# A change to a kernel

A Trainium2 kernel in raw Bass for eight cores. Each change is traced through the code before it is run; then its result is given, and at the end why.

## The inputs

From the reference program:

~~~python
D_MODEL = 4096
BATCH = 1
SEQ = 8192
DEPTH = 1
HEAD_DIM = 128
N_Q_HEADS = D_MODEL // HEAD_DIM
N_KV_HEADS = max(N_Q_HEADS // 4, 1)
GROUP = N_Q_HEADS // N_KV_HEADS
ATTN_WIDTH = N_Q_HEADS * HEAD_DIM
KV_WIDTH = N_KV_HEADS * HEAD_DIM
WINDOW = 128
BLOCK = 128
ROPE_THETA = 500000.0
ROT_DIM = HEAD_DIM // 4
CONV_WIDTH = D_MODEL
CONV_K = 3
RMS_EPS = 1e-6
Q_END = ATTN_WIDTH
K_END = Q_END + KV_WIDTH
V_END = K_END + KV_WIDTH
AG_END = V_END + ATTN_WIDTH
CB_END = AG_END + CONV_WIDTH
CC_END = CB_END + CONV_WIDTH
CX_END = CC_END + CONV_WIDTH
CG_END = CX_END + CONV_WIDTH
MA_END = CG_END + D_MODEL
MB_END = MA_END + D_MODEL
IN_COLS = MB_END
kernel_name = "hybrid_gated_swa_shortconv_encoder"
def setup_inputs(seed: int = 0) -> dict:
    key = jax.random.key(seed)
    ks = jax.random.split(key, 12)
    f32 = jnp.float32
    x = jax.random.normal(ks[0], (BATCH, SEQ, D_MODEL), f32)
    norm_pre = 1.0 + 0.05 * jax.random.normal(ks[1], (DEPTH, D_MODEL), f32)
    w_in = jax.random.normal(ks[2], (DEPTH, D_MODEL, IN_COLS), f32) * D_MODEL ** -0.5
    b_merge = 0.1 * jax.random.normal(ks[3], (DEPTH, 2 * D_MODEL), f32)
    attn_sink = 0.5 * jax.random.normal(ks[4], (DEPTH, N_Q_HEADS), f32)
    conv_w = jax.random.normal(ks[5], (DEPTH, CONV_K, CONV_WIDTH), f32) * CONV_K ** -0.5
    conv_b = 0.05 * jax.random.normal(ks[6], (DEPTH, CONV_WIDTH), f32)
    w_attn_out = jax.random.normal(ks[7], (DEPTH, ATTN_WIDTH, D_MODEL), f32) * ATTN_WIDTH ** -0.5
    w_conv_out = jax.random.normal(ks[8], (DEPTH, CONV_WIDTH, D_MODEL), f32) * CONV_WIDTH ** -0.5
    w_out = jax.random.normal(ks[9], (DEPTH, D_MODEL, D_MODEL), f32) * D_MODEL ** -0.5
    norm_post = 1.0 + 0.05 * jax.random.normal(ks[10], (DEPTH, D_MODEL), f32)
    return {"x": x, "norm_pre": norm_pre, "w_in": w_in, "b_merge": b_merge,
            "attn_sink": attn_sink, "conv_w": conv_w, "conv_b": conv_b,
            "w_attn_out": w_attn_out, "w_conv_out": w_conv_out, "w_out": w_out,
            "norm_post": norm_post}
~~~

## The kernel

This version passes the check below. Parts that the changes do not touch are left out, as marked.

~~~python
import numpy as np
import ml_dtypes
from contextlib import ExitStack
import concourse.bass as bass
import concourse.mybir as mybir
from concourse.bass_utils import run_bass_kernel_spmd
F32 = mybir.dt.float32
BF16 = mybir.dt.bfloat16
AF = mybir.ActivationFunctionType
ALU = mybir.AluOpType
AX = mybir.AxisListType
D = 4096
S = 8192
NCORES = 8
TOK = S // NCORES
EXT = TOK + 256
KC = D // 128
HD = 128
NQH = 32
NKVH = 8
EPS = 1e-6
SCALE = HD ** -0.5
NSLOT = 4
T_Q = 0
T_K = 32
T_V = 40
T_AG = 48
# ... lines 28 to 31 left out
T_MA = 208
T_MB = 240
N_IN = 272
SB_CONST = 16512
SB_RING = SB_CONST + 6144
SB_X = SB_RING + NSLOT * 8192
SB_R = SB_X + KC * EXT * 2
SB_R2 = SB_R + KC * TOK * 2
SB_END = 229344
# ... lines 41 to 49 left out
        self.es = es
        self.esem = {e: Sem(es.enter_context(nc.semaphore("sq_" + e))) for e in COMPUTE}
        self.waited = {e: {} for e in ENGS}
        self.ops = {e: [] for e in ENGS}
    def new_sem(self, name):
        return Sem(self.es.enter_context(self.nc.semaphore(name)))
# ... lines 56 to 66 left out
    def op(self, eng, fn, waits=(), signal=True):
        w = self._waits(eng, waits)
        inc = None
        ticket = None
        if signal:
            s = self.esem[eng]
            s.count += 1
            inc = (s.h, 1)
            ticket = (s, s.count)
        self.ops[eng].append((fn, w, inc))
        return ticket
    def dma(self, eng, out, in_, dsem, waits=()):
        w = self._waits(eng, waits)
        dsem.count += 16
        self.ops[eng].append((lambda e: e.dma_start(out=out, in_=in_), w, (dsem.h, 16)))
        return (dsem, dsem.count)
    def wait_only(self, eng, waits):
        w = self._waits(eng, waits)
        if w:
            self.ops[eng].append((None, w, None))
    def done(self, *engs):
        return [(self.esem[e], self.esem[e].count) for e in engs if self.esem[e].count]
# ... lines 89 to 115 left out
class Ring:
    def __init__(self, cx, slots):
        self.cx = cx
        self.slots = slots
        self.lds = {e: [cx.new_sem("wld_%s%d" % (e, i)) for i in range(len(slots))] for e in ("pool", "sp")}
        self.free = [None] * len(slots)
        self.n = 0
    def load(self, src, eng="pool", waits=()):
        i = self.n % len(self.slots)
        self.n += 1
        t = self.cx.dma(eng, self.slots[i][:], src, self.lds[eng][i], waits=[self.free[i]] + list(waits))
        return i, t
def fl(*ts):
    o = []
    for t in ts:
        if isinstance(t, list):
            o.extend(fl(*t))
        elif t is not None:
            o.append(t)
    return o
def build_nc():
    nc = bass.Bass("TRN2", target_bir_lowering=False)
    din = lambda name, shape, dt=F32: nc.dram_tensor(name, shape, dt, kind="ExternalInput").ap()
    x_ext = din("x_ext", [EXT, D])
    w_in = din("w_in", [N_IN, 128, D])
    w_a = din("w_a", [KC, 128, D])
    w_b = din("w_b", [KC, 128, D])
    w_o = din("w_o", [KC, 128, D])
    bm_d = din("bm", [128, 64])
    sink_d = din("sinkb", [128, NQH])
    convw_d = din("convw", [128, 3 * KC])
    convb_d = din("convb", [128, KC])
# ... lines 148 to 160 stand in the diff
    wo_bf = dscr("wo_bf", [KC, 128, D], BF16)
    with ExitStack() as es:
        cx = Ctx(nc, es)
        at = lambda name, shape, dt, off: nc.alloc_sbuf_tensor_at(name, shape, dt, offset=off)
        cur = [SB_CONST]
        def const(name, shape, dt):
            n = shape[1] * (4 if dt == F32 else 2)
            t = at(name, shape, dt, cur[0])
            cur[0] += (n + 31) // 32 * 32
            assert cur[0] <= SB_RING
# ... lines 171 to 183 stand in the diff
        def region(base):
            pos = [base]
            def take(name, shape, dt):
                n = (4 if dt == F32 else 2)
                for s_ in shape[1:]:
                    n *= s_
                t = at(name, shape, dt, pos[0])
                pos[0] += (n + 31) // 32 * 32
                assert pos[0] <= SB_END, name
                return t
# ... lines 194 to 207 stand in the diff
        mas = [cx.new_sem("mas%d" % i) for i in range(2)]
        wsem = cx.new_sem("wocast")
        osem = [cx.new_sem("ost%d" % i) for i in range(8)]
        xrs = [cx.new_sem("xr%d" % i) for i in range(3)]
        hT = at("hT", [128, KC, EXT], BF16, SB_X)
        OWN2 = [(128, 512), (640, 512)]
# ... lines 214 to 216 left out
        def proj(src, rhs_fn, chunks, inter=None, every=4, kc_waits=None):
            si, lt = ring.load(src)
            wt = ring.slots[si][:].rearrange("p (k c) -> p k c", c=128)
            ticket = None
            for kc in range(KC):
                for ci, (tok0, n, bi) in enumerate(chunks):
                    waits = []
                    if kc == 0:
                        waits = fl(lt, bfree[bi])
                    if kc_waits is not None and ci == 0 and kc in kc_waits:
                        waits = waits + list(kc_waits[kc])
                    lastm = kc == KC - 1 and ci == len(chunks) - 1
                    fn = (lambda e, o=banks[bi][:, 0:n], l=wt[:, kc, :], r=rhs_fn(kc, tok0, n), s=(kc == 0), p=(kc == KC - 1):
                          e.matmul(o, l, r, start=s, stop=p))
                    ticket = cx.op("pe", fn, waits=waits, signal=lastm)
                if inter is not None and kc % every == every - 1 and kc != KC - 1:
                    next(inter, None)
            ring.free[si] = ticket
            return ticket
        P = region(SB_R)
        xt = [P("xt%d" % i, [128, D], F32) for i in range(2)]
        hnb = [P("hnb%d" % i, [128, D], BF16) for i in range(2)]
        junk = P("junk0", [128, D], BF16)
# ... lines 240 to 246 stand in the diff
        hn_free = [None, None]
        bbf = [banks[i][:].bitcast(BF16) for i in range(8)]
        junk_free = None
        for t in range(10):
            b = t % 2
            lt = cx.dma("sp", xt[b][:], x_ext[t * 128:(t + 1) * 128, :], xsem[b], waits=fl(xt_free[b]))
            t_sq = cx.op("act", lambda e, b=b, t=t: e.activation(junk[:], xt[b][:], AF.Square, accum_out=st[:, t:t + 1]),
                         waits=fl(lt, junk_free))
            junk_free = t_sq
            t1 = cx.op("dve", lambda e, t=t: e.tensor_scalar(st[:, 10 + t:11 + t], st[:, t:t + 1], 1.0 / D, EPS,
                                                              ALU.mult, ALU.add), waits=[t_sq])
            t2 = cx.op("act", lambda e, t=t: e.activation(st[:, 20 + t:21 + t], st[:, 10 + t:11 + t], AF.Sqrt),
                       waits=[t1])
            t3 = cx.op("dve", lambda e, t=t: e.reciprocal(st[:, 30 + t:31 + t], st[:, 20 + t:21 + t]), waits=[t2])
            t4 = cx.op("dve", lambda e, b=b, t=t: e.scalar_tensor_tensor(
                hnb[b][:], xt[b][:], st[:, 30 + t:31 + t], gbc[:], ALU.mult, ALU.mult),
                waits=fl(t3, lt, tgb, hn_free[b]))
            xt_free[b] = [t4, t_sq]
            tp = None
            for g in range(4):
                bi = b * 4 + g
                for i in range(8):
                    kc = g * 8 + i
                    tp = cx.op("pe", lambda e, bi=bi, i=i, b=b, kc=kc: e.transpose(
                        bbf[bi][:, i * 128:(i + 1) * 128], hnb[b][:, kc * 128:(kc + 1) * 128], identb[:]),
                        waits=fl(t4, ct, bfree[bi]) if i == 0 else (), signal=(i == 7))
                src = bbf[bi][:, :].rearrange("p (k d) -> p k d", d=128)
                dst = hT[:, g * 8:(g + 1) * 8, t * 128:(t + 1) * 128]
                if g % 2 == 0:
                    ev = cx.op("act", lambda e, src=src, dst=dst: e.activation(dst, src, AF.Copy), waits=[tp])
                else:
                    ev = cx.op("dve", lambda e, src=src, dst=dst: e.tensor_copy(dst, src), waits=[tp])
# ... lines 279 to 534 stand in the diff
        for q in range(8):
            lds.append(cx.dma("sp", agT[:, q * 4:(q + 1) * 4, :], ag_sp[q * 4:(q + 1) * 4].rearrange("j p t -> p j t"),
                              ldq[q], waits=fence))
        rhs_ag = lambda kc, tok0, n: agT[:, kc, tok0:tok0 + n]
        gA_ready = [None, None]
# ... lines 540 to 542 left out
        def emit_LA(j):
            pb = pair()
            tL = proj(w_in[T_MA + j], rhs_h, [(tok0, n, pb[i]) for i, (tok0, n) in enumerate(OWN2)])
            for i in range(2):
                ea = cx.op("act", lambda e, i=i, j=j, pb=pb: e.activation(
                    gA[j % 2][:, i * 512:(i + 1) * 512], banks[pb[i]][:, :], AF.Sigmoid, bias=bm[:, j:j + 1]),
                    waits=fl(tL, gA_free[j % 2]))
                bfree[pb[i]] = [ea]
            gA_ready[j % 2] = ea
        def emit_YA(j):
# ... lines 553 to 555 left out
            for i in range(2):
                vm = cx.op("dve", lambda e, i=i, j=j, pa=pa: e.tensor_tensor(
# ... lines 558 to 571 left out
        P = region(SB_R2)
# ... lines 573 to 578 left out
        fence = cx.done("act", "dve") + ma_spill[-2:]
        cx.wait_only("act", fence)
        cx.wait_only("dve", fence)
        PA = (0, 1, 2)
# ... lines 583 to 588 left out
        for c in range(KC):
# ... lines 590 to 601 left out
            a0 = cx.op("act", lambda e, c=c: e.activation(c0t[:], u[:, 1:1025], AF.Identity, bias=convb[:, c:c + 1],
                                                          scale=convw[:, KC + c:KC + c + 1]), waits=fl(ed, c2_free))
            v1 = cx.op("dve", lambda e, c=c: e.scalar_tensor_tensor(c0t[:], u[:, 0:1024], convw[:, c:c + 1], c0t[:],
                                                                     ALU.mult, ALU.add), waits=fl(a0, ed))
            v2 = cx.op("dve", lambda e, c=c: e.scalar_tensor_tensor(c2t[:], u[:, 2:1026],
                                                                     convw[:, 2 * KC + c:2 * KC + c + 1], c0t[:],
                                                                     ALU.mult, ALU.add), waits=fl(v1, tB_free))
            u_free = v2
            tBk = proj(w_in[T_CB + c], rhs_h, [(tok0, n, PA[i]) for i, (tok0, n) in enumerate(OWN2)])
            for i in range(2):
                vb = cx.op("dve", lambda e, i=i: e.tensor_tensor(tB[:, i * 512:(i + 1) * 512], banks[PA[i]][:, :],
# ... lines 613 to 617 left out
            for i in range(2):
                eg = cx.op("act", lambda e, i=i: e.activation(sgc[:, i * 512:(i + 1) * 512], banks[PB[i]][:, :],
                                                               AF.Silu), waits=fl(tG, tB_free))
                bfree[PB[i]] = [eg]
            tB_free = cx.op("dve", lambda e, c=c: e.tensor_tensor(cbT[:, c, :], tB[:], sgc[:], ALU.mult),
                            waits=fl(eg, vb))
# ... lines 624 to 645 stand in the diff
        tYb = P("tYb", [128, TOK], F32)
        rhs_cb = lambda kc, tok0, n: cbT[:, kc, tok0:tok0 + n]
        gld_free = [cb_done, cb_done]
        mld_free = [h_done, h_done]
        tYb_free = None
        m_done = None
        for j in range(KC):
            jb = j % 2
            pa = pair()
            lg = cx.dma("sp", gld[jb][:], gb_sp[j], gbs[jb], waits=fl(gb_spill[j], gld_free[jb]))
            lm = cx.dma("sp", mld[jb][:], ma_sp[j], mas[jb], waits=fl(ma_spill[j], mld_free[jb]))
            tY = proj(w_b[j], rhs_cb, [(tok0, n, pa[i]) for i, (tok0, n) in enumerate(OWNL)],
                      kc_waits={0: [cb_done]} if j == 0 else None)
            for i in range(2):
                vm = cx.op("dve", lambda e, i=i, jb=jb, pa=pa: e.tensor_tensor(
# ... lines 661 to 670 left out
        P = region(SB_R)
# ... lines 672 to 686 left out
        for half in range(2):
            for c in range(8):
# ... lines 689 to 763 left out
                else:
# ... lines 765 to 767 left out
                    ev = [evac(t) for t in range(4)]
# ... lines 769 to 772 left out
        cx.wait_only("sp", stores)
        cx.wait_only("pool", stores)
        cx.run()
        return nc
def _tiles(w, n):
    r, c = w.shape
    return np.ascontiguousarray(w.reshape(r // 128, 128, c // n, n).transpose(2, 1, 0, 3)).reshape(c // n, 128, r // 128 * n)
# ... lines 780 to 786 stand in the diff
    bm = np.ascontiguousarray(np.asarray(b_merge, f32).reshape(64, 128).T)
    sinkb = np.ascontiguousarray(np.broadcast_to(np.asarray(attn_sink, f32).reshape(1, NQH), (128, NQH)))
    cw = np.asarray(conv_w, f32).reshape(3, KC, 128)
    convw = np.ascontiguousarray(cw.transpose(2, 0, 1).reshape(128, 3 * KC))
    convb = np.ascontiguousarray(np.asarray(conv_b, f32).reshape(KC, 128).T)
# ... lines 792 to 808 stand in the diff
    xpad[128:128 + S] = x2
    in_maps = []
    for c in range(NCORES):
        pos = (np.arange(EXT, dtype=np.int64) + c * TOK - 128)
        posf = np.clip(pos, 0, S - 1).astype(f32)
# ... lines 814 to 829 stand in the diff
    in_maps = _host_prep(x, norm_pre, w_in, b_merge, attn_sink, conv_w, conv_b, w_attn_out, w_conv_out, w_out,
                         norm_post)
    nc = build_nc()
    res = run_bass_kernel_spmd(nc, in_maps, core_ids=list(range(NCORES)))
    outs = [np.asarray(r["out"], dtype=np.float32) for r in res.results]
    return np.concatenate(outs, axis=0).reshape(1, S, D)
~~~

## The check

Each version is built for the chip and then run in the instruction-level simulator with its race detector on. The run must end, and the outputs must be finite and agree with the reference within bounds. A version can fail by a data race, a semaphore race, a deadlock, NaN or inf, wrong values, a read of memory that it has not written, or a refusal by the build. The simulator fills memory that was never written with NaN and refuses most reads of bytes that still belong to an earlier tile. The race detector takes semaphore waits and drains, with what follows from them, as order. Queue order serves between TensorE's matmuls and transposes, except in the row-tile case below; on another engine it does not order a compute instruction's write after an earlier compute instruction's read, whatever the distance. It also counts as data races, when nothing orders them, two engines on one PSUM bank and 32-partition quadrant, reads included; two matmuls from different row tiles of one tiling mode into one bank and quadrant; and two Pool instructions in which different Q7 cores both read or both write the same 16 partitions, the cores being counted from each operand's start partition. A wait on an engine's compute instruction covers its earlier compute instructions. Most reads of SBUF or PSUM bytes last written under another tensor's name are refused, padding included.

## Change 1, to the kernel above

~~~diff
--- before.py
+++ after.py
@@ -148,13 +148,12 @@
     gpost_d = din("gpost", [128, D])
     gprebc_d = din("gprebc", [128, D])
     identb_d = din("identb", [128, 128], BF16)
-    onesb_d = din("onesb", [128, 128], BF16)
-    masks_d = din("masks", [128, 4 * 128], BF16)
-    rm_d = din("rmat", [128, 128])
-    cos_d = din("cosT", [32, EXT])
-    sin_d = din("sinT", [32, EXT])
+    masks_d = din("masks", [128, 3 * 512], BF16)
+    cos_d = din("cosT", [48, EXT])
+    sin_d = din("sinT", [48, EXT])
     out_d = nc.dram_tensor("out", [TOK, D], F32, kind="ExternalOutput").ap()
     dscr = lambda name, shape, dt: nc.dram_tensor(name, shape, dt, kind="Internal").ap()
+    sg_sp = dscr("sg_sp", [KC, 128, TOK], F32)
     ag_sp = dscr("ag_sp", [KC, 128, TOK], BF16)
     ma_sp = dscr("ma_sp", [KC, 128, TOK], F32)
     gb_sp = dscr("gb_sp", [KC, 128, TOK], F32)
@@ -171,13 +170,11 @@
             return t
         bm = const("bm_s", [128, 64], F32)
         sinkb = const("sink_s", [128, NQH], F32)
-        esink = const("esink_s", [128, NQH], F32)
         convw = const("convw_s", [128, 3 * KC], F32)
         convb = const("convb_s", [128, KC], F32)
         identb = const("identb_s", [128, 128], BF16)
-        onesb = const("onesb_s", [128, 128], BF16)
-        masks = const("masks_s", [128, 512], BF16)
-        rmat = const("rmat_s", [128, 128], F32)
+        sinks = const("sinks_s", [128, NQH], F32)
+        masks = const("masks_s", [128, 3 * 512], BF16)
         ssq = const("ssq_s", [128, 64], F32)
         rso = const("rso_s", [128, 32], F32)
         st = const("st_s", [128, 40], F32)
@@ -194,14 +191,16 @@
             return take
         slots = [at("wr%d" % i, [128, D], BF16, SB_RING + i * 8192) for i in range(NSLOT)]
         ring = Ring(cx, slots)
-        banks = [es.enter_context(nc.psum_tensor("bank%d" % i, [128, 512], F32)) for i in range(8)]
+        ps = es.enter_context(nc.psum_tensor("ps", [128, 4096], F32))
+        banks = [ps[:, i * 512:(i + 1) * 512] for i in range(8)]
         bfree = [[] for _ in range(8)]
         csem = cx.new_sem("const")
         xsem = [cx.new_sem("xld%d" % i) for i in range(2)]
         gsem = cx.new_sem("gprel")
         gsem2 = cx.new_sem("gpostl")
         tsem = cx.new_sem("tabs")
-        ksem = cx.new_sem("kswap")
+        sgs = [cx.new_sem("sgs%d" % i) for i in range(2)]
+        ags = [cx.new_sem("ags%d" % i) for i in range(2)]
         ldq = [cx.new_sem("ldq%d" % i) for i in range(8)]
         spl = [cx.new_sem("spl%d" % i) for i in range(2)]
         gbs = [cx.new_sem("gbs%d" % i) for i in range(2)]
@@ -240,7 +239,7 @@
         gbc = P("gbc", [128, D], F32)
         ct = None
         for (s_t, d_t) in [(bm, bm_d), (sinkb, sink_d), (convw, convw_d), (convb, convb_d), (identb, identb_d),
-                           (onesb, onesb_d), (masks, masks_d), (rmat, rm_d)]:
+                           (masks, masks_d)]:
             ct = cx.dma("sp", s_t[:], d_t, csem)
         tgb = cx.dma("sp", gbc[:], gprebc_d, gsem)
         xt_free = [None, None]
@@ -279,256 +278,273 @@
                 bfree[bi] = [ev]
             hn_free[b] = tp
         cx.wait_only("pe", fl(bfree))
-        P = region(SB_R)
-        kT = P("kT", [128, NKVH, EXT], BF16)
-        vtok = P("vtok", [128, 10, 1024], BF16)
-        cosT = P("cosT_s", [32, EXT], F32)
-        sinS = P("sinS_s", [32, EXT], F32)
-        att_base = SB_R + 2 * 20480 + 2 * EXT * 4
-        P = region(att_base)
-        k32 = P("k32", [32, EXT], F32)
-        ksw = P("ksw", [32, EXT], F32)
-        kt1 = P("kt1", [32, EXT], F32)
-        kt2 = P("kt2", [32, EXT], F32)
-        vT_sb = [P("vTsb%d" % i, [128, EXT], BF16) for i in range(2)]
-        fence = cx.done("pe", "act", "dve")
-        tc1 = cx.dma("sp", cosT[:], cos_d, tsem, waits=fence)
-        tc2 = cx.dma("sp", sinS[:], sin_d, tsem, waits=fence)
-        cx.wait_only("act", cx.done("dve"))
-        cx.wait_only("dve", cx.done("act"))
-        sets = [(0, 1, 2), (3, 4, 5)]
-        CH3 = [(0, 512), (512, 512), (1024, 256)]
-        pending = None
-        k_post = None
-        vsb_free = [None, None]
-        for ti in range(16):
-            isk = ti < 8
-            g = ti % 8
-            bs = sets[ti % 2]
-            tk = proj(w_in[(T_K if isk else T_V) + g], rhs_h, [(tok0, n, bs[i]) for i, (tok0, n) in enumerate(CH3)])
-            if pending is not None:
-                pending()
-                pending = None
-            if isk:
-                for i, (tok0, n) in enumerate(CH3):
-                    ea = cx.op("act", lambda e, g=g, i=i, tok0=tok0, n=n, bs=bs: e.activation(
-                        kT[:, g, tok0:tok0 + n], banks[bs[i]][:, 0:n], AF.Copy), waits=[tk])
-                    ed = cx.op("act", lambda e, i=i, tok0=tok0, n=n, bs=bs: e.activation(
-                        k32[0:32, tok0:tok0 + n], banks[bs[i]][0:32, 0:n], AF.Copy), waits=fl(tk, k_post))
-                    bfree[bs[i]] = [ed]
-                d1 = cx.dma("sp", ksw[0:16, :], k32[16:32, :], ksem, waits=fl(ed, k_post))
-                d2 = cx.dma("sp", ksw[16:32, :], k32[0:16, :], ksem, waits=fl(ed, k_post))
-                o1 = cx.op("dve", lambda e: e.tensor_tensor(kt1[:], k32[:], cosT[:], ALU.mult),
-                           waits=fl(ed, tc1, tc2, k_post))
-                o2 = cx.op("dve", lambda e: e.tensor_tensor(kt2[:], ksw[:], sinS[:], ALU.mult),
-                           waits=fl(d1, d2, tc2, k_post))
-                k_post = cx.op("dve", lambda e, g=g: e.tensor_tensor(kT[0:32, g, :], kt1[:], kt2[:], ALU.add),
-                               waits=[o1, o2, ea])
-            else:
-                vb = ti % 2
-                for i, (tok0, n) in enumerate(CH3):
-                    ea = cx.op("act", lambda e, vb=vb, i=i, tok0=tok0, n=n, bs=bs: e.activation(
-                        vT_sb[vb][:, tok0:tok0 + n], banks[bs[i]][:, 0:n], AF.Copy), waits=fl(tk, vsb_free[vb]))
-                    bfree[bs[i]] = [ea]
-                def post(g=g, vb=vb, ea=ea):
-                    for t in range(10):
-                        bi = 6 + t // 5
-                        tpt = cx.op("pe", lambda e, bi=bi, t=t, vb=vb: e.transpose(
-                            bbf[bi][:, (t % 5) * 128:(t % 5 + 1) * 128], vT_sb[vb][:, t * 128:(t + 1) * 128], identb[:]),
-                            waits=fl(ea, bfree[bi]) if t % 5 == 0 else (), signal=(t % 5 == 4))
-                        if t % 5 == 4:
-                            c1 = cx.op("dve", lambda e, g=g, bi=bi, t=t: e.tensor_copy(
-                                vtok[:, t - 4:t + 1, g * 128:(g + 1) * 128],
-                                bbf[bi][:, 0:640].rearrange("p (t d) -> p t d", d=128)), waits=[tpt])
-                            bfree[bi] = [c1]
-                    vsb_free[vb] = tpt
-                pending = post
-        pending()
-        P = region(att_base)
-        qT = [P("qT%d" % i, [128, TOK], BF16) for i in range(2)]
-        q32 = P("q32", [128, TOK], F32)
-        qsw = P("qsw", [32, TOK], F32)
-        sg = [P("sg%d" % i, [128, TOK], F32) for i in range(2)]
-        pT = [P("pT%d" % i, [128, 384], BF16) for i in range(3)]
-        sgt = P("sgt", [128, TOK], F32)
-        rden = P("rden", [128, 512], F32)
-        agf = P("agf", [128, 512], F32)
-        agout = [P("agout%d" % i, [128, TOK], BF16) for i in range(2)]
-        cx.wait_only("act", cx.done("dve", "pe"))
-        cx.wait_only("dve", cx.done("act", "pe"))
-        t_es = cx.op("act", lambda e: e.activation(esink[:], sinkb[:], AF.Exp), waits=[ct])
-        A = (0, 1)
-        B = (2, 3)
-        A_free = fl(bfree[0], bfree[1])
-        B_free = fl(bfree[2], bfree[3])
-        q_ready = [None, None]
-        q_free = [None, None]
-        sg_ready = [None, None]
-        sg_free = [None, None]
-        sgt_free = None
-        rot_free = None
-        s_free = [fl(bfree[4]), fl(bfree[5])]
-        pT_free = [None, None, None]
-        acc_free = fl(bfree[6], bfree[7])
-        ag_free = [None, None]
-        cnt = {"s": 0, "p": 0}
-        ag_spill = []
-        rden_free = None
-        agf_free = None
-        def attention(h):
-            nonlocal acc_free, rden_free, agf_free
-            g = h // 4
-            hb = h % 2
-            last_s = None
-            for hf in range(2):
-                tiles = list(range(4 * hf, 4 * hf + 6))
-                info = {}
-                def emit_S(t):
-                    nonlocal last_s
-                    n_lo = max(t - 2, 4 * hf)
-                    n_hi = min(t, 4 * hf + 3)
-                    N = (n_hi - n_lo + 1) * 128
-                    si = cnt["s"] % 2
-                    cnt["s"] += 1
-                    pi = cnt["p"] % 3
-                    cnt["p"] += 1
-                    sb_ = banks[4 + si]
-                    mlist = []
-                    for n in range(n_lo, n_hi + 1):
-                        mi = None
-                        if n == t:
-                            mi = 0 if t == 0 else 1
-                        elif n == t - 2:
-                            mi = 3 if t == 9 else 2
-                        if mi is not None:
-                            mlist.append(((n - n_lo) * 128, mi))
-                    ts = cx.op("pe", lambda e, sb_=sb_, t=t, n_lo=n_lo, N=N: e.matmul(
-                        sb_[:, 0:N], kT[:, g, t * 128:(t + 1) * 128], qT[hb][:, n_lo * 128:n_lo * 128 + N],
-                        start=True, stop=True), waits=fl(q_ready[hb], s_free[si]), signal=(len(mlist) == 0))
-                    for k_, (off, mi) in enumerate(mlist):
-                        lastm = (k_ == len(mlist) - 1)
-                        ts = cx.op("pe", lambda e, sb_=sb_, off=off, mi=mi: e.matmul(
-                            sb_[:, off:off + 128], identb[:], masks[:, mi * 128:(mi + 1) * 128],
-                            start=False, stop=True, skip_group_check=True), signal=lastm)
-                    last_s = ts
-                    te = cx.op("act", lambda e, sb_=sb_, pi=pi, N=N: e.activation(
-                        pT[pi][:, 0:N], sb_[:, 0:N], AF.Exp, scale=SCALE), waits=fl(ts, pT_free[pi], t_es))
-                    s_free[si] = [te]
-                    info[t] = (pi, n_lo, N, te)
-                def emit_PV(t):
-                    pi, n_lo, N, te = info[t]
-                    c0 = (n_lo - 4 * hf) * 128
-                    first = (t == tiles[0])
-                    cx.op("pe", lambda e, t=t, pi=pi, c0=c0, N=N, first=first: e.matmul(
-                        banks[6][:, c0:c0 + N], vtok[:, t, g * 128:(g + 1) * 128], pT[pi][:, 0:N],
-                        start=first, stop=True, skip_group_check=True),
-                        waits=fl(te, acc_free if first else None), signal=False)
-                    td = cx.op("pe", lambda e, pi=pi, c0=c0, N=N, first=first: e.matmul(
-                        banks[7][:, c0:c0 + N], onesb[:], pT[pi][:, 0:N],
-                        start=first, stop=True, skip_group_check=True), signal=True)
-                    pT_free[pi] = td
-                    return td
-                emit_S(tiles[0])
-                yield
-                td = None
-                for i, t in enumerate(tiles):
-                    if i + 1 < len(tiles):
-                        emit_S(tiles[i + 1])
-                    td = emit_PV(t)
-                    yield
-                e1 = cx.op("act", lambda e, h=h: e.activation(rden[:], banks[7][:], AF.Ln, bias=esink[:, h:h + 1]),
-                           waits=fl(td, t_es, rden_free))
-                e2 = cx.op("act", lambda e: e.activation(rden[:], rden[:], AF.Exp, scale=-1.0), waits=[e1])
-                e3 = cx.op("dve", lambda e: e.tensor_tensor(agf[:], banks[6][:], rden[:], ALU.mult),
-                           waits=fl(e2, td, agf_free))
-                e4 = cx.op("dve", lambda e, hf=hf, hb=hb: e.tensor_tensor(
-                    agout[hb][:, hf * 512:(hf + 1) * 512], agf[:], sg[hb][:, hf * 512:(hf + 1) * 512],
-                    ALU.mult), waits=fl(e3, sg_ready[hb], ag_free[hb]))
-                acc_free = [e3, e1]
-                rden_free = e3
-                agf_free = e4
-            q_free[hb] = last_s
-            sg_free[hb] = e4
-            dsp = cx.dma("sp", ag_sp[h], agout[hb][:], spl[hb], waits=[e4])
-            ag_free[hb] = dsp
-            ag_spill.append(dsp)
-        for h in range(NQH + 1):
-            gen = attention(h - 1) if h >= 1 else None
-            if h < NQH:
-                hb = h % 2
-                bfree[0] = bfree[1] = fl(A_free)
-                tq = proj(w_in[T_Q + h], rhs_h, [(tok0, n, A[i]) for i, (tok0, n) in enumerate(OWN2)], inter=gen)
-                for i in range(2):
-                    ea = cx.op("act", lambda e, hb=hb, i=i: e.activation(
-                        qT[hb][:, i * 512:(i + 1) * 512], banks[A[i]][:, :], AF.Copy), waits=fl(tq, q_free[hb]))
-                    ed = cx.op("act", lambda e, i=i: e.activation(
-                        q32[:, i * 512:(i + 1) * 512], banks[A[i]][:, :], AF.Copy), waits=fl(tq, rot_free))
-                def rot_hook(hb=hb, ea=ea, ed=ed):
-                    nonlocal A_free, rot_free
-                    for i in range(2):
-                        tr = cx.op("pe", lambda e, i=i: e.matmul(
-                            banks[A[i]][:, :], rmat[:], q32[:, i * 512:(i + 1) * 512], start=True, stop=True),
-                            waits=fl(ea, ed, ct), signal=(i == 1))
-                    for i in range(2):
-                        ev = cx.op("act", lambda e, i=i: e.activation(
-                            qsw[:, i * 512:(i + 1) * 512], banks[A[i]][0:32, :], AF.Copy), waits=fl(tr, rot_free))
-                    o1 = cx.op("dve", lambda e: e.tensor_tensor(q32[0:32, :], q32[0:32, :], cosT[:, 128:128 + TOK],
-                                                                ALU.mult), waits=fl(tr, ed, rot_free))
-                    o2 = cx.op("dve", lambda e: e.tensor_tensor(qsw[:], qsw[:], sinS[:, 128:128 + TOK], ALU.mult),
-                               waits=fl(ev, rot_free))
-                    o3 = cx.op("dve", lambda e, hb=hb: e.tensor_tensor(qT[hb][0:32, :], q32[0:32, :], qsw[:], ALU.add),
-                               waits=fl(o1, o2, ea, q_free[hb]))
-                    rot_free = o3
-                    A_free = [ea, ed, ev]
-                    q_ready[hb] = [o3, ea]
-                A_free = [ea, ed]
-                q_ready[hb] = None
-                def g_inter(gen=gen, hook=rot_hook):
-                    step = 0
-                    fin = gen is None
-                    while True:
-                        if step == 1:
-                            hook()
-                        if not fin:
-                            try:
-                                next(gen)
-                            except StopIteration:
-                                fin = True
-                        step += 1
-                        yield
-                bfree[2] = bfree[3] = fl(B_free)
-                tg = proj(w_in[T_AG + h], rhs_h, [(tok0, n, B[i]) for i, (tok0, n) in enumerate(OWN2)],
-                          inter=g_inter())
-                for i in range(2):
-                    a1 = cx.op("act", lambda e, i=i: e.activation(
-                        sgt[:, i * 512:(i + 1) * 512], banks[B[i]][:, :], AF.Exp, scale=-1.0), waits=fl(tg, sgt_free))
-                    a2 = cx.op("act", lambda e, i=i: e.activation(
-                        sgt[:, i * 512:(i + 1) * 512], sgt[:, i * 512:(i + 1) * 512], AF.Ln, bias=1.0), waits=[a1])
-                    ea = cx.op("act", lambda e, i=i: e.activation(
-                        sgt[:, i * 512:(i + 1) * 512], sgt[:, i * 512:(i + 1) * 512], AF.Exp, scale=-1.0), waits=[a2])
-                    eb = cx.op("dve", lambda e, hb=hb, i=i: e.tensor_tensor(
-                        sg[hb][:, i * 512:(i + 1) * 512], banks[B[i]][:, :], sgt[:, i * 512:(i + 1) * 512],
-                        ALU.mult), waits=fl(ea, sg_free[hb]))
-                sgt_free = eb
-                B_free = [ea, eb]
-                sg_ready[hb] = eb
-            if gen is not None:
-                for _ in gen:
-                    pass
-        bfree[0] = bfree[1] = fl(A_free)
-        bfree[2] = bfree[3] = fl(B_free)
-        bfree[4], bfree[5] = s_free
-        bfree[6] = bfree[7] = fl(acc_free)
         np_ = [0]
         def pair():
             p = PAIRS[np_[0] % 4]
             np_[0] += 1
             return p
+        sgst = [at("sgst%d" % i, [128, TOK], F32, SB_END - 8224 + i * 4096) for i in range(2)]
+        sgst_free = [None, None]
+        sg_spill = []
+        for h in range(NQH):
+            pb = pair()
+            tg = proj(w_in[T_AG + h], rhs_h, [(tok0, n, pb[i]) for i, (tok0, n) in enumerate(OWN2)])
+            for i in range(2):
+                ea = cx.op("act", lambda e, h=h, i=i, pb=pb: e.activation(
+                    sgst[h % 2][:, i * 512:(i + 1) * 512], banks[pb[i]][:, :], AF.Silu), waits=fl(tg, sgst_free[h % 2]))
+                bfree[pb[i]] = [ea]
+            sgst_free[h % 2] = cx.dma("sp", sg_sp[h], sgst[h % 2][:], spl[h % 2], waits=[ea])
+            sg_spill.append(sgst_free[h % 2])
+        P = region(SB_R)
+        cosT = P("cosT_s", [48, EXT], F32)
+        sinT = P("sinT_s", [48, EXT], F32)
+        kT = [P("kT%d" % i, [128, EXT], BF16) for i in range(2)]
+        vtok = [P("vtok%d" % i, [128, 10, 128], BF16) for i in range(2)]
+        qT = [P("qT%d" % i, [128, 4, TOK], BF16) for i in range(2)]
+        rt = P("rt", [48, TOK], F32)
+        rsw = P("rsw", [48, TOK], F32)
+        pr = [P("pr%d" % i, [128, 385], F32) for i in range(4)]
+        pb16 = [P("pb%d" % i, [128, 384], BF16) for i in range(6)]
+        pT = [P("pT%d" % i, [128, 768], BF16) for i in range(2)]
+        sgl = [P("sgl%d" % i, [128, 4, 512], F32) for i in range(2)]
+        ago = [P("ago%d" % i, [128, 4, 512], BF16) for i in range(2)]
+        nm = P("nm", [128, 8], F32)
+        den = P("den", [128, 8], F32)
+        rden = P("rden", [128, 8], F32)
+        fence = cx.done("pe", "act", "dve") + sg_spill[-2:]
+        tc1 = cx.dma("sp", cosT[:], cos_d, tsem, waits=fence)
+        tc2 = cx.dma("sp", sinT[:], sin_d, tsem, waits=fence)
+        cx.wait_only("act", fence)
+        cx.wait_only("dve", fence)
+        t_sk = cx.op("dve", lambda e: e.tensor_scalar(sinks[:], sinkb[:], 1.0 / SCALE, None, ALU.mult), waits=[ct])
+        s2 = ps[:, 4 * 512:6 * 512].rearrange("p (b n) -> p b n", n=512)
+        sS = [None, None]
+        t_rz = cx.op("dve", lambda e: e.memset(rsw[0:32, :], 0.0))
+        k_free = [None, None]
+        v_free = [None, None]
+        q_free = [None, None]
+        k_ready = [None, None]
+        v_ready = [None, None]
+        q_ready = [None, None]
+        rot_free = t_rz
+        pr_free = [None] * 4
+        pb_free = [None] * 6
+        pT_free = [None, None]
+        sgl_free = [None, None]
+        sgl_ready = [None, None]
+        ago_free = [None, None]
+        ag_spill = []
+        def rotary(psrc, n, off, tab, dst, waits):
+            nonlocal rot_free
+            v = rt[:, off:off + n]
+            w1 = rsw[:, off:off + n]
+            cs, sn = tab(cosT), tab(sinT)
+            sh = (lambda a: a.rearrange("p (a b) -> p a b", b=128)) if len(psrc.shape) == 3 else (lambda a: a)
+            o1 = cx.op("dve", lambda e: e.tensor_tensor(sh(w1)[0:16], psrc[32:48], sn[32:48], ALU.mult),
+                       waits=fl(waits, rot_free, tc1, tc2))
+            o2 = cx.op("dve", lambda e: e.tensor_tensor(sh(w1)[32:48], psrc[0:16], sn[0:16], ALU.mult),
+                       waits=fl(waits, rot_free))
+            o3 = cx.op("dve", lambda e: e.tensor_tensor(sh(v), psrc[0:48], cs[0:48], ALU.mult),
+                       waits=fl(waits, rot_free))
+            o4 = cx.op("dve", lambda e: e.tensor_tensor(dst, sh(v), sh(w1), ALU.add), waits=[o1, o2, o3])
+            rot_free = o4
+            return o3, o4
+        ext_mid = lambda t: t[:, 128:128 + TOK]
+        halo = lambda t: t.rearrange("p (a b) -> p a b", b=128)[:, 0::9, :]
+        def unit_S(u):
+            g, n, hp = u // 16, (u % 16) // 2, u % 2
+            gb = g % 2
+            if u % 16 == 0:
+                sS[0] = cx.op("dve", lambda e, g=g: e.tensor_copy(
+                    s2[:, :, 385:386], sinks[:, 4 * g:4 * g + 2].rearrange("p (a b) -> p a b", b=1)),
+                    waits=fl(bfree[4], bfree[5], t_sk))
+                sS[1] = cx.op("dve", lambda e, g=g: e.tensor_copy(
+                    s2[:, :, 0:1], sinks[:, 4 * g + 2:4 * g + 4].rearrange("p (a b) -> p a b", b=1)),
+                    waits=fl(bfree[4], bfree[5], t_sk))
+            if n % 4 == 0 and hp == 0:
+                th = n // 4
+                sgl_ready[th] = cx.dma("sp", sgl[th][:], sg_sp[4 * g:4 * g + 4, :, th * 512:(th + 1) * 512]
+                                       .rearrange("h p t -> p h t"), sgs[th], waits=fl(sgl_free[th], sg_spill[-2:], t_rz))
+            for i in range(2):
+                hl = hp * 2 + i
+                ts = cx.op("pe", lambda e, i=i, hl=hl, n=n, gb=gb: e.matmul(
+                    banks[4 + i][:, 1:385], qT[gb][:, hl, n * 128:(n + 1) * 128], kT[gb][:, n * 128:n * 128 + 384],
+                    start=True, stop=True), waits=fl(k_ready[gb], q_ready[gb], bfree[4 + i], sS))
+            if u % 16 == 15:
+                k_free[gb] = ts
+                q_free[gb] = ts
+            mi = 0 if n == 0 else (2 if n == 7 else 1)
+            uc = (u % 4) * 2
+            lo = 1 - hp
+            edges = s2[:, :, 1:385].rearrange("p b (k n) -> p b k n", n=128)[:, :, 0::2, :]
+            m1 = cx.op("dve", lambda e, mi=mi: e.tensor_tensor(
+                edges, edges, masks[:, mi * 512:(mi + 1) * 512].rearrange("p (b k n) -> p b k n", b=2, k=2), ALU.add),
+                waits=[ts])
+            m2 = cx.op("dve", lambda e, lo=lo, uc=uc: e.reduce_max(nm[:, uc:uc + 2], s2[:, :, lo:lo + 385], AX.X, negate=True),
+                       waits=[m1])
+            m3 = cx.op("dve", lambda e, uc=uc: e.tensor_scalar(nm[:, uc:uc + 2], nm[:, uc:uc + 2], SCALE, None, ALU.mult),
+                       waits=[m2])
+            te = []
+            for i in range(2):
+                hl = hp * 2 + i
+                te.append(cx.op("act", lambda e, i=i, hl=hl, uc=uc, lo=lo: e.activation(
+                    pr[hl][:], banks[4 + i][:, lo:lo + 385], AF.Exp, bias=nm[:, uc + i:uc + i + 1], scale=SCALE,
+                    accum_out=den[:, uc + i:uc + i + 1]), waits=fl(m3, pr_free[hl])))
+                bfree[4 + i] = [te[i]]
+            rd = cx.op("dve", lambda e, uc=uc: e.reciprocal(rden[:, uc:uc + 2], den[:, uc:uc + 2]), waits=fl(te))
+            for i in range(2):
+                hl = hp * 2 + i
+                bi = (u % 3) * 2 + i
+                sc = cx.op("act", lambda e, i=i, hl=hl, bi=bi, uc=uc, hp=hp: e.activation(
+                    pb16[bi][:], pr[hl][:, hp:hp + 384], AF.Copy, scale=rden[:, uc + i:uc + i + 1]),
+                    waits=fl(rd, te[i], pb_free[bi]))
+                pr_free[hl] = sc
+            p_ready[u] = sc
+        def unit_T(u):
+            for k in range(3):
+                for i in range(2):
+                    bi = (u % 3) * 2 + i
+                    tt = cx.op("pe", lambda e, k=k, i=i, bi=bi: e.transpose(
+                        bbf[6][:, k * 256 + i * 128:k * 256 + (i + 1) * 128], pb16[bi][:, k * 128:(k + 1) * 128],
+                        identb[:]), waits=fl(p_ready[u], bfree[6]) if k + i == 0 else (), signal=(k == 2 and i == 1))
+            pb_free[(u % 3) * 2] = pb_free[(u % 3) * 2 + 1] = tt
+            ev = cx.op("act", lambda e, b=u % 2: e.activation(pT[b][:], bbf[6][:, 0:768], AF.Copy),
+                       waits=fl(tt, pT_free[u % 2]))
+            bfree[6] = [ev]
+            pT_ready[u] = ev
+        def unit_V(u):
+            g, n, hp = u // 16, (u % 16) // 2, u % 2
+            gb = g % 2
+            c0 = hp * 256
+            for k in range(3):
+                tv = cx.op("pe", lambda e, k=k, n=n, gb=gb, c0=c0, b=u % 2: e.matmul(
+                    banks[7][:, c0:c0 + 256], vtok[gb][:, n + k, :], pT[b][:, k * 256:(k + 1) * 256],
+                    start=(k == 0), stop=(k == 2)),
+                    waits=fl(v_ready[gb], pT_ready[u], bfree[7]) if k == 0 else (), signal=(k == 2))
+            pT_free[u % 2] = tv
+            if u % 16 == 15:
+                v_free[gb] = tv
+            th, nn = n // 4, n % 4
+            av = cx.op("dve", lambda e, hp=hp, th=th, nn=nn, c0=c0: e.tensor_tensor(
+                ago[th][:, hp * 2:hp * 2 + 2, nn * 128:(nn + 1) * 128],
+                banks[7][:, c0:c0 + 256].rearrange("p (a b) -> p a b", b=128),
+                sgl[th][:, hp * 2:hp * 2 + 2, nn * 128:(nn + 1) * 128], ALU.mult),
+                waits=fl(tv, sgl_ready[th], ago_free[th]))
+            bfree[7] = [av]
+            if nn == 3 and hp == 1:
+                sgl_free[th] = av
+                ago_free[th] = cx.dma("sp", ag_sp[4 * g:4 * g + 4, :, th * 512:(th + 1) * 512].rearrange("h p t -> p h t"),
+                                      ago[th][:], ags[th], waits=[av])
+                ag_spill.append(ago_free[th])
+        p_ready = {}
+        pT_ready = {}
+        def attention():
+            for s in range(18 * NKVH + 8):
+                for fn, back in ((unit_S, 0), (unit_T, 2), (unit_V, 3)):
+                    g, r = divmod(s - back, 18)
+                    if s >= back and r < 16 and g < NKVH:
+                        fn(g * 16 + r)
+                yield
+        gen = None
+        def slot():
+            if gen is not None:
+                next(gen, None)
+        def hooked(src, chunks, bks):
+            si, lt = ring.load(src)
+            wt = ring.slots[si][:].rearrange("p (k c) -> p k c", c=128)
+            for kc in range(KC):
+                for ci, ((tok0, n), bi) in enumerate(zip(chunks, bks)):
+                    fn = (lambda e, o=banks[bi][:, 0:n], l=wt[:, kc, :], r=rhs_h(kc, tok0, n), s=(kc == 0), p=(kc == KC - 1):
+                          e.matmul(o, l, r, start=s, stop=p))
+                    t = cx.op("pe", fn, waits=fl(lt, bfree[bi]) if kc == 0 else (),
+                              signal=(kc == KC - 1 and ci == len(chunks) - 1))
+                if kc % 8 == 7 and kc != KC - 1:
+                    slot()
+            ring.free[si] = t
+            return t, wt, si
+        def keys(g):
+            gb = g % 2
+            t, wt, si = hooked(w_in[T_K + g], OWN2, (0, 1))
+            hx = hT[:].rearrange("p k (a b) -> p k a b", b=128)
+            for kc in range(KC):
+                th = cx.op("pe", lambda e, kc=kc: e.matmul(
+                    banks[3][:, 0:256].rearrange("p (a b) -> p a b", b=128), wt[:, kc, :], hx[:, kc, 0::9, :],
+                    start=(kc == 0), stop=(kc == KC - 1)), waits=fl(bfree[3]) if kc == 0 else (), signal=(kc == KC - 1))
+            ring.free[si] = th
+            for i in range(2):
+                ea = cx.op("act", lambda e, gb=gb, i=i: e.activation(
+                    kT[gb][:, 128 + i * 512:128 + (i + 1) * 512], banks[i][:], AF.Copy), waits=fl(t, k_free[gb]))
+            for i in range(2):
+                o3, o4 = rotary(banks[i][:], 512, i * 512, lambda tb, i=i: tb[:, 128 + i * 512:128 + (i + 1) * 512],
+                                kT[gb][0:48, 128 + i * 512:128 + (i + 1) * 512], fl(t, ea, k_free[gb]))
+                bfree[i] = [o3, ea]
+            p3 = banks[3][:, 0:256].rearrange("p (a b) -> p a b", b=128)
+            ea = cx.op("act", lambda e, gb=gb: e.activation(halo(kT[gb][:]), p3, AF.Copy), waits=fl(th, k_free[gb]))
+            o3, o4 = rotary(p3, 256, 0, lambda tb: halo(tb[:]), halo(kT[gb][:])[0:48], fl(th, ea, k_free[gb]))
+            bfree[3] = [o3, ea]
+            k_ready[gb] = [o4, ea]
+        def values(g):
+            gb = g % 2
+            si, lt = ring.load(w_in[T_V + g])
+            wt = ring.slots[si][:].rearrange("p (k c) -> p k c", c=128)
+            for t in range(10):
+                bi = (2, 3, 2)[t // 4]
+                col = (t % 4) * 128
+                for kc in range(KC):
+                    tv = cx.op("pe", lambda e, bi=bi, col=col, kc=kc, t=t: e.matmul(
+                        banks[bi][:, col:col + 128], hT[:, kc, t * 128:(t + 1) * 128], wt[:, kc, :],
+                        start=(kc == 0), stop=(kc == KC - 1)),
+                        waits=fl(lt, bfree[bi]) if kc == 0 and t % 4 == 0 else (), signal=(kc == KC - 1))
+                if t % 4 == 3 or t == 9:
+                    n = t % 4 + 1
+                    ev = cx.op("act", lambda e, gb=gb, bi=bi, t=t, n=n: e.activation(
+                        vtok[gb][:, t - n + 1:t + 1, :], banks[bi][:, 0:n * 128].rearrange("p (a b) -> p a b", b=128),
+                        AF.Copy), waits=fl(tv, v_free[gb]))
+                    bfree[bi] = [ev]
+                if t in (2, 5, 8):
+                    slot()
+            ring.free[si] = tv
+            v_ready[gb] = [ev]
+        def queries(g):
+            gb = g % 2
+            for hl in range(4):
+                bks = ((0, 1), (2, 3))[hl % 2]
+                t, _, _ = hooked(w_in[T_Q + 4 * g + hl], OWN2, bks)
+                for i in range(2):
+                    ea = cx.op("act", lambda e, gb=gb, hl=hl, i=i, b=bks[i]: e.activation(
+                        qT[gb][:, hl, i * 512:(i + 1) * 512], banks[b][:], AF.Copy), waits=fl(t, q_free[gb]))
+                for i in range(2):
+                    o3, o4 = rotary(banks[bks[i]][:], 512, i * 512, lambda tb, i=i: tb[:, 128 + i * 512:128 + (i + 1) * 512],
+                                    qT[gb][0:48, hl, i * 512:(i + 1) * 512], fl(t, ea, q_free[gb]))
+                    bfree[bks[i]] = [o3, ea]
+            q_ready[gb] = [o4, ea]
+        gst = [at("gst%d" % i, [128, TOK], F32, SB_END - 8224 + i * 4096) for i in range(2)]
+        gst_free = fl(sg_spill[-1])
+        gst_free = [gst_free, gst_free]
+        gb_spill = []
+        def emit_LB(j, bks, task):
+            tL = task(j, bks)
+            for i in range(2):
+                ea = cx.op("act", lambda e, i=i, j=j, b=bks[i], o=gst[j % 2]: e.activation(
+                    o[:, i * 512:(i + 1) * 512], banks[b][:, :], AF.Sigmoid, bias=bm[:, 32 + j:33 + j]),
+                    waits=fl(tL, gst_free[j % 2]))
+                bfree[bks[i]] = [ea]
+            gst_free[j % 2] = cx.dma("sp", gb_sp[j], gst[j % 2][:], spl[j % 2], waits=[ea])
+            gb_spill.append(gst_free[j % 2])
+        for g in range(NKVH):
+            keys(g)
+            values(g)
+            queries(g)
+            if g == 0:
+                gen = attention()
+        NFILL = 10
+        for j in range(NFILL):
+            emit_LB(j, ((0, 1), (2, 3))[j % 2], lambda j, bks: hooked(w_in[T_MB + j], OWN2, bks)[0])
         P = region(SB_R)
         agT = P("agT", [128, KC, TOK], BF16)
         gA = [P("gA%d" % i, [128, TOK], F32) for i in range(2)]
         mst = [P("mst%d" % i, [128, TOK], F32) for i in range(2)]
-        fence = cx.done("pe", "act", "dve") + ag_spill[-2:]
+        fence = cx.done("pe", "act", "dve") + ag_spill[-2:] + gb_spill[-2:]
         cx.wait_only("act", fence)
         cx.wait_only("dve", fence)
         lds = []
@@ -624,22 +640,16 @@
             wo_cast = cx.dma("pool", wo_bf[c], w_o[c], wsem)
         cb_done = tB_free
         P = region(SB_R2)
-        gst = [P("gst%d" % i, [128, TOK], F32) for i in range(2)]
+        gst = [P("gst%db" % i, [128, TOK], F32) for i in range(2)]
         gld = [P("gld%d" % i, [128, TOK], F32) for i in range(2)]
         cx.wait_only("act", cx.done("dve"))
-        gst_free = [None, None]
-        gb_spill = []
-        for j in range(KC):
-            pb = pair()
-            tL = proj(w_in[T_MB + j], rhs_h, [(tok0, n, pb[i]) for i, (tok0, n) in enumerate(OWN2)])
-            for i in range(2):
-                ea = cx.op("act", lambda e, i=i, j=j, pb=pb: e.activation(
-                    gst[j % 2][:, i * 512:(i + 1) * 512], banks[pb[i]][:, :], AF.Sigmoid, bias=bm[:, 32 + j:33 + j]),
-                    waits=fl(tL, gst_free[j % 2]))
-                bfree[pb[i]] = [ea]
-            gst_free[j % 2] = cx.dma("sp", gb_sp[j], gst[j % 2][:], spl[j % 2], waits=[ea])
-            gb_spill.append(gst_free[j % 2])
-        h_done = tL
+        def task_LB(j, bks):
+            nonlocal h_done
+            h_done = proj(w_in[T_MB + j], rhs_h, [(tok0, n, bks[i]) for i, (tok0, n) in enumerate(OWN2)])
+            return h_done
+        h_done = None
+        for j in range(NFILL, KC):
+            emit_LB(j, pair(), task_LB)
         P = region(SB_X)
         mT = [P("mT%d" % i, [128, KC, 512], BF16) for i in range(2)]
         mld = [P("mld%d" % i, [128, TOK], F32) for i in range(2)]
@@ -780,7 +790,10 @@
 def _host_prep(x, norm_pre, w_in, b_merge, attn_sink, conv_w, conv_b, w_attn_out, w_conv_out, w_out, norm_post):
     f32 = np.float32
     x2 = np.asarray(x, f32).reshape(S, D)
-    w_in2 = _tiles(np.asarray(w_in, f32).reshape(D, -1), 128)
+    cols = np.arange(N_IN * 128)
+    hd = cols[:T_V * 128].reshape(-1, 128)
+    cols[:T_V * 128] = hd[:, np.concatenate([np.arange(16), np.arange(32, 48), np.arange(16, 32), np.arange(48, 128)])].ravel()
+    w_in2 = _tiles(np.asarray(w_in, f32).reshape(D, -1)[:, cols], 128)
     w_a2 = _tiles(np.asarray(w_attn_out, f32).reshape(D, D), 128)
     w_b2 = _tiles(np.asarray(w_conv_out, f32).reshape(D, D), 128)
     w_o2 = np.ascontiguousarray(np.asarray(w_out, f32).reshape(4, 8, 128, 8, 512).transpose(3, 0, 2, 1, 4)).reshape(KC, 128, D)
@@ -792,17 +805,10 @@
     gpost = np.ascontiguousarray(np.broadcast_to(np.asarray(norm_post, f32).reshape(1, D), (128, D)))
     gprebc = np.ascontiguousarray(np.broadcast_to(np.asarray(norm_pre, f32).reshape(1, D), (128, D)))
     identb = np.eye(128, dtype=f32).astype(ml_dtypes.bfloat16)
-    onesb = np.ones((128, 128), dtype=f32).astype(ml_dtypes.bfloat16)
-    jj = np.arange(128)[:, None]
-    ii = np.arange(128)[None, :]
-    NEG = np.float32(-30000.0)
-    mL = np.where(jj >= ii, np.float32(0.0), NEG).astype(f32)
-    mR = np.where(jj <= ii, np.float32(0.0), NEG).astype(f32)
-    full = np.full((128, 128), NEG, f32)
-    rmat = np.zeros((128, 128), f32)
-    for p in range(16):
-        rmat[p + 16, p] = 1.0
-        rmat[p, p + 16] = 1.0
+    qi = np.arange(128)[:, None]
+    kj = np.arange(384)[None, :]
+    band = (kj >= qi) & (kj <= qi + 256)
+    NEG = np.float32(-1e30)
     rot = 32
     inv_freq = (np.float32(500000.0) ** (-np.arange(0, rot, 2, dtype=f32) / np.float32(rot))).astype(f32)
     xpad = np.zeros((S + 256, D), f32)
@@ -814,16 +820,20 @@
         ang = (posf[:, None] * inv_freq[None, :]).astype(f32)
         cosv = np.cos(ang).astype(f32).T
         sinv = np.sin(ang).astype(f32).T
-        cosT = np.ascontiguousarray(np.concatenate([cosv, cosv], axis=0))
-        sinS = np.ascontiguousarray(np.concatenate([-sinv, sinv], axis=0))
-        masks = np.concatenate([full if c == 0 else mL, mL, mR, full if c == NCORES - 1 else mR], axis=1)
+        one = np.ones_like(cosv)
+        cosT = np.ascontiguousarray(np.concatenate([cosv, one, cosv], axis=0))
+        sinT = np.ascontiguousarray(np.concatenate([sinv, 0 * one, -sinv], axis=0))
+        lo = band & ((kj >= 128) | (c > 0))
+        hi = band & ((kj < 256) | (c < NCORES - 1))
+        edge = [np.where(m, np.float32(0.0), NEG).reshape(128, 1, 3, 128)[:, :, 0::2] for m in (lo, band, hi)]
+        masks = np.concatenate([np.broadcast_to(m, (128, 2, 2, 128)).reshape(128, 512) for m in edge], axis=1)
         in_maps.append({
             "x_ext": np.ascontiguousarray(xpad[c * TOK:c * TOK + EXT]),
             "w_in": w_in2, "w_a": w_a2, "w_b": w_b2, "w_o": w_o2,
             "bm": bm, "sinkb": sinkb, "convw": convw, "convb": convb, "gpost": gpost, "gprebc": gprebc,
-            "identb": identb, "onesb": onesb,
+            "identb": identb,
             "masks": np.ascontiguousarray(masks).astype(ml_dtypes.bfloat16),
-            "cosT": cosT, "sinT": sinS, "rmat": rmat,
+            "cosT": cosT, "sinT": sinT,
         })
     return in_maps
 def kernel(x, norm_pre, w_in, b_merge, attn_sink, conv_w, conv_b, w_attn_out, w_conv_out, w_out, norm_post):
~~~

### Trace

1. Inventory, in the diff's order.
- Inputs: `onesb`, `rmat` go; `masks` becomes [128, 1536]; cos/sin get 48 rows; DRAM `sg_sp` appears.
- Constants: `esink`, `onesb`, `rmat` go; `sinks` comes, `masks` grows.
- PSUM: one tensor `ps`, `banks` are slices; sems `sgs`, `ags` replace `ksem`.
- K/V/Q phase replaced: gate pass into `sgst`, then `keys`, `values`, `queries` on banks 0-3, and a generator (`unit_S` banks 4,5; `unit_T` bank 6; `unit_V` bank 7).
- Ten `emit_LB` fillers use `gst` near SB_END; the other 22 use a new `gst` in SB_R2.
- Host: Q/K columns permuted, masks and tables rebuilt.

2. Space. Constants: 256+128+384+128+256+128+3072+256+128+160 = 4896 of 6144. SB_RING 22656, SB_X 55424, SB_R 137344, SB_R2 202880. From SB_R: tables 10240, kT 15360, vtok 20480, qT 36864, rt/rsw 45056, pr 4×1568 → 51328, pb 55936, pT 59008, sgl 75392, ago 83584, three small tiles 83680. `gst`/`sgst` start at SB_END-8224, which is SB_R+83776. That clears by 96 bytes and ends 32 below SB_END.

3. `sgst` bytes. The norm phase ends at SB_R+73728 (xt 32768, hnb 16384, junk 8192, gbc 16384), so there is no overlap. Does `gst[0]`, which waits only for `sg_spill[-1]`, overwrite `sgst[0]` under its spill? `cx.wait_only("act", fence)` holds `sg_spill[-2:]`, which includes h=30.

4. Sem `spl`. Spill h+2 follows an `ea` that waited for `sgst_free[h % 2]`, so one DMA per semaphore is in flight. The first gb spill follows the act fence. At j=10 `gst_free[0]` is still spill 8.

5. Generator count. `keys` gives 3 slots (kc 7, 15, 23), `values` 3, `queries` 12: 18 per group. Group 0 has none; 7×18 = 126, plus 10×3 = 156. The last real unit, `unit_V(127)`, is at s = 126+15+3 = 144, the 145th call. It is issued before the `fence` for `agT`.

6. Double buffers. Group g's S units run in iteration g+1. `k_free` and `q_free` are set at s=18g+15, before `keys(g+2)`. `v_free` is set at s=18g+18, the first slot inside `keys(g+2)`, before `values(g+2)` reads it. That last V reads `v_ready[gb]` before it is replaced. Every ticket is from an earlier emitted operation, so no cycle can form.

7. unit_S, u=0. The sink copies wait for bfree[4], bfree[5]; matmuls wait for `sS`. Columns 1:385 are written, sinks sit in 385 and 0. hp=0 reads 1:386, hp=1 reads 0:385, all written. Does `start=True` destroy the sinks? The Trainium skill's PSUM page says the flag clears written bits, not data, and no later matmul accumulates on those columns. At u=16 the copies wait for both heads' `te`.

8. Bank conflicts on 4,5. `m1` waits for the second matmul, whose wait covers the first; `m2`, `m3` chain; both Exps wait for `m3`; the next matmuls wait for `te`. DVE has no PSUM read after `m2`, so bfree = `te` is enough.

9. Small tiles at u+4. `m2` writing nm is behind ts, itself behind te(u+3). `te` writing den waits for m3(u+4), which covers rd(u). `rd` writing rden waits for te(u+4), later on act than sc(u). `pr` waits for `sc` of u-2.

10. pb16 rotates by three: `unit_S(u)` needs tt(u-3), emitted one step earlier. pT rotates by two: T(u) at step u+2 takes tv(u-2) from step u+1. At a group border T(r=15) falls on 18g+17, before the next S at 18g+18. Bank 6 and bank 7 alternate through `[ev]` and `[av]`; one `av` finishes before the other half is written.

11. sgl/ago. Load th=0 at r=0, th=1 at r=8. V of r=7 sets sgl_free[0] at 18g+10; V of r=15 sets sgl_free[1] at 18g+18, before next r=8. `t_rz` carries the fence for the first loads. Spills on `ags[th]` are one in flight, and `ag_spill[-2:]` names both.

12. Rotary. Rows hold x1, pass-through, x2. `o1` gives -x2·sin in rows 0:16, `o2` gives x1·sin in 32:48, rows 16:32 stay zero from `t_rz`, cos there is one. Starts are 0 or 32; o1's two inputs both start at 32, and only one is in PSUM. `o4` overwrites act's kT rows: order comes from `ea` in the waits of o1. The same permutation on Q and K keeps the dot product.

13. Banks 0-3. `keys` uses 0,1 and 3 for halo blocks 0 and 9 (`0::9` of ten). `values` fills bank 2 with t 0-3, bank 3 with 4-7, bank 2 with 8, 9, each first matmul behind bfree. Each t's group is finished before the next start flag clears the bits. `ring.free[si] = th` replaces `t` before another load.

14. Masks. Keys n·128..+384 against query 128+qi: band qi ≤ kj ≤ qi+256; the middle block is fully inside, so only blocks 0 and 2 need adding. `edges` is three free dims (2, 2, 128), fp32 in PSUM, one PSUM input. Cores 0 and 7 mask the outer block at n=0 and n=7. -1e30 gives exp 0, and the row maximum stays finite.

15. Values. `sinks` = sink/SCALE, later scaled back; `accum_out` over 385 columns includes the sink. Transposes give [key, query] at k·256+i·128, matching V's rhs and ago's head index. All 768 columns of bank 6 are written before `ev`.

16. Removed waits. `t_es` made act wait for `ct`. Who orders `bm` for `emit_LB` now? PE's first transposes wait for `ct`, and act waits for PE. DVE gets it from `t_sk`, before `m1` reads `masks`.

17. Later `gst`. `emit_LB` reads the rebound `gst`; act waits for DVE first. `h_done` is the last proj ticket, and fillers reading hT are earlier on PE. `agT` overwrites all attention tiles behind done(pe, act, dve), `ag_spill[-2:]` and `gb_spill[-2:]`; those waits also cover the old gst bytes for the conv phase.

18. Operand forms. `AF.Copy` with a per-partition `scale` is the least familiar; the Trainium skill's ScalarE page allows pointer scale operands, and the passing code has one with Identity. Uses of `banks` in left-out lines cannot be seen.

19. Weighing. No printed line leaves an access unordered or unwritten. The riskiest access is the sink column kept across matmuls in banks 4 and 5, closed by `waits=fl(k_ready[gb], q_ready[gb], bfree[4 + i], sS)` and by the start flag touching only bits. The forecast is a pass, with some doubt left for builder rules.

Verdict before the run: it passes the check (chance of passing: 82 in 100).

### Result

The version passed the check. It also gave the right result on a Trainium2 chip.

## Why change 1 passed

A near version failed with a data race:

~~~text
RaceCondition: Single-core race (core 0)
WRITE(gst0b_109) without proper synchronization with prior op WRITE(sgl0_88) that updates sgs0 to 128, but this WRITE only waited on sgs0 >= 112. The prior op is SDMA packets on HWDGE queue of SP (qSPDynamicHW) engines 0,1,2,3,4,5,6,7,8,9,10,11,12,13,14,15 (#78 on engine 0).
Prior Instruction I-37999 :  SP DMACopy out=[dt.float32@sgl0_88_set:[[2048, 128], [512, 4], [1, 512]]] in=[dt.float32@sg_sp_set+3670016:[[1024, 128], [131072, 4], [1, 512]]] queue=qSPDynamicHW mode=Copy oob_is_err=True cce_op=AluOpType.bypass single_packet=False ant_dge_precooked=True  update:S[sgs0]+=16
[cut]
~~~

From that version to this one:

~~~diff
--- before.py
+++ after.py
@@ -526,6 +526,6 @@
             tL = task(j, bks)
             for i in range(2):
-                ea = cx.op("act", lambda e, i=i, j=j, b=bks[i]: e.activation(
-                    gst[j % 2][:, i * 512:(i + 1) * 512], banks[b][:, :], AF.Sigmoid, bias=bm[:, 32 + j:33 + j]),
+                ea = cx.op("act", lambda e, i=i, j=j, b=bks[i], o=gst[j % 2]: e.activation(
+                    o[:, i * 512:(i + 1) * 512], banks[b][:, :], AF.Sigmoid, bias=bm[:, 32 + j:33 + j]),
                     waits=fl(tL, gst_free[j % 2]))
                 bfree[bks[i]] = [ea]
~~~

The delicate place is the name `gst`, bound twice: first near `SB_END`, then again by `gst = [P("gst%db" % i, ...)]` in `SB_R2`. The ops are only queued as lambdas and are issued at `cx.run()`. A free name in a lambda body is looked up at that point, while a default argument is fixed when `emit_LB` is called. `o=gst[j % 2]` therefore gives the ten fillers the tile near `SB_END`, 96 bytes past the attention tiles.

The near version had `gst[j % 2]` in the body. The filler Sigmoids then wrote the second tiles. The first of these starts at SB_R+65536 and ends at SB_R+69632; `sgl0` covers SB_R+59008 to 67200. The message names this pair: `gst0b_109` against the load of `sgl0_88`. Source offset 3670016 is 28×131072, so this is group 7's load, the eighth on `sgs0` (128); the writer had waited only for 112. That load is issued in filler 0's first slot, and nothing orders the Sigmoid after it. The spill's `gst[j % 2][:]` is evaluated at once, so it would still have read the first tiles (likely; the message stops at the race). The deciding rule is Python's binding rule applied to the printed code; the message confirms it.

The trace in hindsight. The forecast was right, but the reason that separates the two versions is missing. Step 17 comes nearest, "`emit_LB` reads the rebound `gst`", for the later calls; no step asks which tile the queued filler lambdas see at `cx.run()`, or quotes `o=gst[j % 2]`. Step 2's sums recount correctly (83680, 83776, 96 bytes) and the gap protects the fillers only because of that binding. Step 5's count also holds: 145 − 126 puts the last unit in the 19th filler slot, so attention still runs beside fillers 0 to 6. One clause of step 17 is too wide: `agT` covers only SB_R to SB_R+65536, and with `gA` and `mst` the new tiles reach SB_R+81920, so the last 1760 bytes of the attention tiles (the end of `ago1`, then `nm`, `den` and `rden`) are not overwritten there. The order it claims from the fence still holds. Step 18 left the hidden uses of `banks` and the pointer `scale` with `AF.Copy` open; the simulator pass settles both for the checker, and the chip's right result supports them there.

To carry over. When a change rebinds a buffer name in a builder that queues lambdas and issues them at the end, check for each lambda whether the buffer is captured as a default argument or looked up late, and what lives in the bytes of the later binding.
